# A change to a kernel

A Trainium2 kernel in Tile for eight cores. Each change is traced through the code before it is run; then its result is given, and at the end why.

## The inputs

From the reference program:

~~~python
D_MODEL = 2048
BATCH = 1
SEQ = 512
DEPTH = 1
CHUNK = 64
HEAD_DIM = 128
N_HEADS_SB = 8
N_HEADS_FOX = 8
W_SB = N_HEADS_SB * HEAD_DIM
W_FOX = N_HEADS_FOX * HEAD_DIM
MIX_WIDTH = W_SB + W_FOX
IN_COLS = 3 * W_SB + 3 * W_FOX + N_HEADS_FOX
D_FF = 4 * D_MODEL
Q_BLOCK = 128
EPS = 1e-6
kernel_name = "hybrid_stickbreaking_fox_block"
_drawn_inputs = setup_float32
def setup_float32(seed: int = 0) -> dict:
    key = jax.random.key(0)
    ks = jax.random.split(key, 12)
    f32 = jnp.float32
    x = jax.random.normal(ks[0], (BATCH, SEQ, D_MODEL), f32)
    g_attn = 1.0 + 0.05 * jax.random.normal(ks[1], (DEPTH, D_MODEL), f32)
    w_in = jax.random.normal(ks[2], (DEPTH, D_MODEL, IN_COLS), f32) * D_MODEL ** -0.5
    b_f = jax.random.uniform(ks[3], (DEPTH, N_HEADS_FOX), f32, 1.0, 4.0)
    g_out_sb = 1.0 + 0.05 * jax.random.normal(ks[4], (DEPTH, W_SB), f32)
    g_out_fox = 1.0 + 0.05 * jax.random.normal(ks[5], (DEPTH, W_FOX), f32)
    w_out = jax.random.normal(ks[6], (DEPTH, MIX_WIDTH, D_MODEL), f32) * MIX_WIDTH ** -0.5
    g_mlp = 1.0 + 0.05 * jax.random.normal(ks[7], (DEPTH, D_MODEL), f32)
    w_up = jax.random.normal(ks[8], (DEPTH, D_MODEL, D_FF), f32) * D_MODEL ** -0.5
    w_down = jax.random.normal(ks[9], (DEPTH, D_FF, D_MODEL), f32) * D_FF ** -0.5
    g_final = 1.0 + 0.05 * jax.random.normal(ks[10], (D_MODEL,), f32)
    return {"x": x, "g_attn": g_attn, "w_in": w_in, "b_f": b_f,
            "g_out_sb": g_out_sb, "g_out_fox": g_out_fox, "w_out": w_out,
            "g_mlp": g_mlp, "w_up": w_up, "w_down": w_down, "g_final": g_final}
def setup_float32(seed=0):
    import zlib
    import numpy as np
    out = dict(_drawn_inputs(seed))
    spreads = {}
    factors = {}
    for name, (base, spread) in spreads.items():
        noise = np.random.default_rng([zlib.crc32(name.encode()), seed]).standard_normal(out[name].shape)
        drawn = base * np.exp(spread * noise) if base else spread * noise
        out[name] = __import__('jax').numpy.asarray(drawn.astype(out[name].dtype))
    for name, factor in factors.items():
        out[name] = (out[name] * factor).astype(out[name].dtype)
    return out
def setup_inputs():
    return {k: jnp.asarray(v).astype(jnp.bfloat16) for k, v in setup_float32(0).items()}
~~~

## The kernel

This version passes the check below. Parts that the changes do not touch are left out, as marked.

~~~python
import numpy as np
from concourse import mybir, bass
BF = mybir.dt.bfloat16
F32 = mybir.dt.float32
ACT = mybir.ActivationFunctionType
OP = mybir.AluOpType
AX = mybir.AxisListType
EPS = 1e-6
SCALE = 128 ** -0.5
BIG = -1.0e30
SSP = 1
def input_shard_spec():
    a = ("core_a", "core_b", "hbm")
    return {"x": (None, None, a), "g_attn": (None, a), "w_up": (None, None, a), "w_down": (None, a, None)}
def kernel(tc, ins, outs):
    nc = tc.nc
    x, w_in, w_out = ins["x"], ins["w_in"], ins["w_out"]
    w_up, w_down = ins["w_up"], ins["w_down"]
    out = outs[0]
    G8 = [list(range(8))]
    sp_pid = nc.sync.partition_id()
    tab = np.zeros((128, 16), np.float32)
    for p in range(128):
        tab[p, p % 16] = 1.0
    tab_d = nc.inline_tensor(tab)
    from contextlib import ExitStack
    es = ExitStack()
    with es:
        cp = es.enter_context(tc.sbuf_pool(name="cp", bufs=1))
        wp = es.enter_context(tc.sbuf_pool(name="wp", bufs=1))
        rp = es.enter_context(tc.sbuf_pool(name="rp", bufs=1))
        sp = es.enter_context(tc.sbuf_pool(name="sp", bufs=2))
        pp = es.enter_context(tc.psum_pool(name="pp", bufs=1))
        def ps(shape, dt=F32):
            return pp.tile(shape, dt, tag="mm", name="mm", bufs=2)
        def pz(shape, dt=F32):
            return pp.tile(shape, dt, tag="pz", name="pz", bufs=4)
        def pt_(shape, dt=F32):
            return pp.tile(shape, dt, tag="pt", name="pt", bufs=2)
        nc.scalar.preload_act_table_set("natural_log_exp_and_others")
        es.enter_context(tc.manual_schedule(engines={mybir.EngineType.PE, mybir.EngineType.DVE, mybir.EngineType.Activation, mybir.EngineType.SP}))
        early = tc.sbuf_pool(name="early", bufs=1)
        ep = early.__enter__()
        xr = ep.tile([128, 4, 256], BF, name="xr")
        grow = cp.tile([34, 128], BF, name="grow")
        garow = cp.tile([2, 128], BF, name="garow")
        nc.scalar.dma_start(out=xr[:, 0:2, :], in_=x[0, 0:256, :].rearrange("(b t) d -> t b d", b=2))
        nc.scalar.dma_start(out=garow[:], in_=ins["g_attn"][0].rearrange("(k p) -> k p", p=128))
        nc.scalar.dma_start(out=xr[:, 2:4, :], in_=x[0, 256:512, :].rearrange("(b t) d -> t b d", b=2))
        nc.scalar.dma_start(out=grow[0:16, :], in_=ins["g_mlp"][0].rearrange("(k p) -> k p", p=128))
        nc.scalar.dma_start(out=grow[18:34, :], in_=ins["g_final"][:].rearrange("(k p) -> k p", p=128))
        sq = ep.tile([128, 4, 2, 128], BF, name="xsq")
        xg = ep.tile([128, 4, 2, 128], BF, name="xg")
        def load_w(dst, col, n=128, parts=1, sel=None):
            st = 16 // parts
            for a in range(0, 16, st) if sel is None else (sel * st,):
                nc.sync.dma_start(
                    out=dst[:, a:a + st, :],
                    in_=w_in[0, a * 128:(a + st) * 128, bass.ds(sp_pid * n + col, n)]
                    .rearrange("(k p) c -> p k c", p=128))
        wq_s = ep.tile([128, 16, 128], BF, name="wq_s")
        wk_s = ep.tile([128, 16, 128], BF, name="wk_s")
        wq_f = ep.tile([128, 16, 128], BF, name="wq_f")
        wk_f = ep.tile([128, 16, 128], BF, name="wk_f")
        wvf = ep.tile([128, 16, 129], BF, name="wvf")
        wvs = ep.tile([128, 16, 128], BF, name="wvs")
        load_w(wq_s[:], 0, parts=2, sel=0)
        load_w(wk_s[:], 1024, parts=2, sel=0)
        tabs = cp.tile([128, 16], F32, name="tabs")
        bfr = cp.tile([128, 1], BF, name="bfr")
        wo = wp.tile([128, 2, 2048], BF, name="wo")
        wu = [wp.tile([128, 16, 256], BF, name=f"wu{c}") for c in range(4)]
        def loads_2():
            load_w(wq_f[:], 3072, parts=2)
            load_w(wvf[:, :, 0:128], 5120)
            nc.sync.dma_start(out=grow[16:17, :], in_=ins["g_out_sb"][0:1, bass.ds(sp_pid * 128, 128)])
            nc.sync.dma_start(out=grow[17:18, :], in_=ins["g_out_fox"][0:1, bass.ds(sp_pid * 128, 128)])
            load_w(wvf[:, :, 128:129], 6144, 1)
            nc.sync.dma_start(out=bfr[:], in_=ins["b_f"][0, bass.ds(sp_pid, 1)].partition_broadcast(128))
            load_w(wk_f[:], 4096)
            load_w(wvs[:], 2048)
            nc.sync.dma_start(out=tabs[:], in_=tab_d[:])
            nc.sync.dma_start(out=wo[:, 0, :], in_=w_out[0, bass.ds(sp_pid * 128, 128), :])
            nc.sync.dma_start(out=wo[:, 1, :], in_=w_out[0, bass.ds(sp_pid * 128 + 1024, 128), :])
            for c in range(4):
                nc.sync.dma_start(out=wu[c][:], in_=w_up[0, :, c * 256:(c + 1) * 256].rearrange("(k p) c -> p k c", p=128))
        wz = cp.tile([128, 512], BF, name="wz")
        nc.vector.memset(wz[:], 0.0)
        g = nc.gpsimd
        ones = cp.tile([128, 128], BF, name="ones")
        g.memset(ones[:], 1.0)
        ident = cp.tile([128, 128], BF, name="ident")
        g.affine_select(out=ident[:], in_=ones[:], pattern=[[-1, 128]], compare_op=OP.is_equal,
                        fill=0.0, base=0, channel_multiplier=1)
        onesf = cp.tile([128, 128], F32, name="onesf")
        g.memset(onesf[:], 1.0)
        identf = cp.tile([128, 128], F32, name="identf")
        g.affine_select(out=identf[:], in_=onesf[:], pattern=[[-1, 128]], compare_op=OP.is_equal,
                        fill=0.0, base=0, channel_multiplier=1)
        epsb = cp.tile([128, 1], F32, name="epsb")
        g.memset(epsb[:], EPS)
        bf32 = cp.tile([128, 1], F32, name="bf32")
        esel = cp.tile([128, 16], BF, name="esel")
        def warm(n, w=512):
            if n:
                p = pt_([128, 512])
                for _ in range(n):
                    nc.tensor.matmul(p[:, 0:w], lhsT=wz[:, 0:128], rhs=wz[:, 0:w], start=True, stop=True)
        warm(5)
        gT = cp.tile([128, 2], F32, name="gT")
# ... lines 111 to 113 left out
        hh = [rp.tile([128, 2, 8, 16, 16], BF, name=f"hh{h}") for h in range(2)]
        xrT = cp.tile([128, 16, 64], BF, name="xrT")
        xraw = ep.tile([128, 8, 2, 4, 16], BF, name="xraw")
        hx = ep.tile([128, 4, 16, 128], BF, name="hx")
        ssr = ep.tile([SSP, 512], BF, name="ssr")
        ssg = ep.tile([8 * SSP, 512], BF, name="ssg")
        rB = ep.tile([128, 512], F32, name="rB")
        rC = cp.tile([128, 4], F32, name="rC")
        def hT(k, b0, b1):
            return hx[:, b0, k] if b1 == b0 + 1 else hx[:, b0:b1, k]
        def gather_x(cc):
            ps4 = []
            def gather(b):
                view = hx[:, b].rearrange("p (r a) t -> p r (a t)", r=8)
                inc = cc.remote_dma_broadcast_einops(view, xg[:, b].rearrange("p a t -> p (a t)"),
                                                     remote_sem=cc.sems[8 + b], repeat="R p f -> S p R f")
                cc.wait_inc(cc.sems[8 + b], inc, acquire=[view])
            for b in range(4):
                p = pz([128, 2, 128])
# ... lines 133 to 148 left out
            inc = cc.remote_dma_broadcast_einops(ssg[:], ssr[:], remote_sem=cc.sems[12], repeat="R p f -> S (R p) f")
            cc.wait_inc(cc.sems[12], inc, acquire=[ssg[:]])
            gather(2)
            gather(3)
# ... lines 153 to 160 left out
        def token_scales():
            p = pz([128, 512])
            nc.tensor.matmul(p[:], lhsT=ones[0:8 * SSP, :], rhs=ssg[:], start=True, stop=True)
            pc = pt_([128, 4])
            for b in range(4):
                nc.tensor.matmul(pc[:, b:b + 1], lhsT=ssg[:, b * 128:(b + 1) * 128], rhs=ones[0:8 * SSP, 0:1],
                                 start=(b == 0), stop=True, skip_group_check=True)
            for src, dst in ((p, rB), (pc, rC)):
                nc.scalar.activation(dst[:], src[:], ACT.Ln, bias=epsb[:], scale=1.0 / (2048 * SSP))
                nc.scalar.activation(dst[:], dst[:], ACT.Exp, scale=-0.5)
        def residual(cc):
            nc.scalar.copy(xraw[0:1, 0, 0, 0, 0:1], xraw[0:1, 0, 0, 0, 0:1])
            view = xrT[:].rearrange("p (r a) c -> p r (a c)", r=8)
            inc = cc.remote_dma_broadcast_einops(view, xraw[:].rearrange("p s a b t -> p s (a b t)"),
                                                 remote_sem=cc.sems[13], rearrange="R p S f -> S p R f")
            cc.wait_inc(cc.sems[13], inc, acquire=[view])
        gT2 = cp.tile([128, 34], F32, name="gT2")
        def gains2():
            gp2 = pt_([128, 64], BF)
            nc.tensor.transpose(gp2[:, 0:34], grow[:, :], ident[0:34, 0:34])
            nc.vector.tensor_copy(gT2[:], gp2[:, 0:34])
        qs = cp.tile([128, 512], BF, name="qs")
        ks = cp.tile([128, 512], BF, name="ks")
        qf = cp.tile([128, 512], BF, name="qf")
        kf = cp.tile([128, 512], BF, name="kf")
        vs = [cp.tile([128, 128], BF, name=f"vs{i}") for i in range(4)]
        vf = [cp.tile([128, 128], BF, name=f"vf{i}") for i in range(4)]
        fl = [cp.tile([128, 2], F32, name=f"fl{h}") for h in range(2)]
        def qkv_pair():
            pq, pk = ps([128, 512]), ps([128, 512])
            def part(p, w, k0, k1, b0, b1):
                for k in range(k0, k1):
                    nc.tensor.matmul(p[:, b0 * 128:b1 * 128], lhsT=w[:, k, :], rhs=hT(k, b0, b1),
                                     start=(k == 0 and b0 == 0), stop=True, skip_group_check=True)
# ... lines 195 to 203 left out
            nc.vector.tensor_tensor(out=ks[:], in0=pk[:], in1=rB[:], op=OP.mult)
        def qkv_qf(hook):
            p = ps([128, 512])
            for k in range(16):
                nc.tensor.matmul(p[:], lhsT=wq_f[:, k, :], rhs=hT(k, 0, 4), start=(k == 0), stop=(k == 15))
                if k == 7:
                    hook()
            yield
            nc.vector.scalar_tensor_tensor(out=qf[:], in0=p[:], scalar=SCALE, in1=rB[:], op0=OP.mult, op1=OP.mult)
        def qkv_kf(h):
            p = ps([128, 256])
            w = slice(h * 256, (h + 1) * 256)
            for k in range(16):
                nc.tensor.matmul(p[:], lhsT=wk_f[:, k, :], rhs=hT(k, 2 * h, 2 * h + 2), start=(k == 0), stop=(k == 15))
            yield
            nc.vector.tensor_tensor(out=kf[:, w], in0=p[:], in1=rB[:, w], op=OP.mult)
        def qkv_v(i, fox_side, act=False, bank=ps, hook=None):
            h, b = i // 2, i % 2
            n = 129 if fox_side else 128
# ... lines 223 to 237 left out
        crow = [cp.tile([128, 128], BF, name=f"crow{h}") for h in range(2)]
        chls = [cp.tile([128, 128], BF, name=f"chl{h}") for h in range(2)]
        for h in range(2):
            g.memset(chls[h][:], 0.0)
        def gates(h):
            ab = sp.tile([128, 2], F32, tag="g_ab", name="g_ab")
            nc.scalar.activation(ab[:], fl[h][:], ACT.Abs)
            e = sp.tile([128, 2], F32, tag="g_e", name="g_e")
            nc.scalar.activation(e[:], ab[:], ACT.Exp, scale=-1.0)
            l = sp.tile([128, 2], F32, tag="g_l", name="g_l")
            nc.scalar.activation(l[:], e[:], ACT.Ln, bias=1.0)
            yield
            lf = sp.tile([128, 2], F32, tag="g_lf", name="g_lf")
            nc.vector.scalar_tensor_tensor(out=lf[:], in0=fl[h][:], scalar=0.0, in1=l[:], op0=OP.min, op1=OP.subtract)
            hib = cp.tile([128, 2], BF, name=f"lfh{h}")
            nc.vector.tensor_copy(hib[:], lf[:])
            lob = cp.tile([128, 2], BF, name=f"lfl{h}")
# ... lines 255 to 271 left out
        mixT = cp.tile([128, 4, 2, 128], BF, name="mixT")
        def head_out(h, head, o, rs, bs=(0, 1)):
            n = len(bs)
            ss = sp.tile([128, n], F32, tag="hss", name="hss", bufs=4)
            for m, b in enumerate(bs):
                junk = sp.tile([128, 128], BF, tag="hj", name="hj")
                nc.scalar.activation(junk[:], o[:, m, :], ACT.Square, accum_out=ss[:, m:m + 1],
                                     **({} if rs is None else {"scale": rs[:, b:b + 1]}))
            lnv = sp.tile([128, n], F32, tag="hln", name="hln", bufs=4)
            nc.scalar.activation(lnv[:], ss[:], ACT.Ln, bias=epsb[:], scale=1.0 / 128)
            r = sp.tile([128, n], F32, tag="hr", name="hr", bufs=4)
            nc.scalar.activation(r[:], lnv[:], ACT.Exp, scale=-0.5)
            yield
            on = sp.tile([128, n, 128], BF, tag="on", name="on", bufs=4)
# ... lines 286 to 303 left out
        def sb(h):
# ... lines 305 to 320 left out
            def chain(jp):
                ab = sp.tile([128, 2, 256], F32, tag="ab", name="ab")
                nc.scalar.activation(ab[:], zp[jp][:], ACT.Abs)
                nc.scalar.activation(ab[:], ab[:], ACT.Exp, scale=-1.0)
                nc.scalar.activation(ab[:], ab[:], ACT.Ln, bias=1.0)
                abt[jp] = ab
            def split(jp):
                s = sp.tile([128, 2, 256], F32, tag="spl", name="spl")
                nc.vector.scalar_tensor_tensor(out=s[:], in0=zp[jp][:], scalar=0.0, in1=abt[jp][:], op0=OP.max, op1=OP.add)
                th = sp.tile([128, 2, 256], BF, tag="sphi", name="sphi", bufs=3)
                nc.vector.tensor_copy(th[:], s[:])
                tl = sp.tile([128, 2, 256], BF, tag="splo", name="splo", bufs=3)
                nc.vector.tensor_tensor(out=tl[:], in0=s[:], in1=th[:], op=OP.subtract)
                hi[jp] = th
                lo[jp] = tl
# ... lines 336 to 343 left out
            for jp in reversed(range(n2)):
# ... lines 345 to 356 left out
                a = sp.tile([128, 2, 256], BF, tag="aT", name="aT", bufs=3)
# ... lines 358 to 373 left out
        def fox(h):
            nm = sp.tile([128, 2], F32, tag="nm", name="nm")
            p = sp.tile([128, 2, 512], BF, tag="pf", name="pf")
            s = sp.tile([128, 2], F32, tag="psm", name="psm")
# ... lines 378 to 409 left out
            pT = sp.tile([128, 7, 128], BF, tag="pT", name="pT")
            for m0, m1 in ((0, 3), (3, 7)) if h else ((0, n),):
                nc.vector.tensor_copy(pT[:, m0:m1, :], tp[:, m0:m1, :])
            rs = sp.tile([128, 2], F32, tag="prs", name="prs")
# ... lines 414 to 416 left out
            for bs in groups:
# ... lines 418 to 425 left out
                if bs == (0,):
                    yield
        def fin_gen(gn):
            for _ in gn:
                pass
        rcv = [rp.tile([128, 2048], BF, name=f"rcv{b}") for b in range(4)]
        wT = [cp.tile([128, 16, 16], F32, name=f"wT{b}") for b in range(4)]
        ev2 = [cp.tile([128, 1], F32, name=f"ev2_{b}") for b in range(4)]
        def a2a(cc, sem, dst, src):
            inc = cc.remote_dma_broadcast_einops(dst[:], src[:], remote_sem=sem, rearrange="R (S t) f -> S (R t) f")
            cc.wait_inc(sem, inc, acquire=[dst[:]])
        def outproj(i, hook=None, act=(0, 2)):
            pt = sp.tile([128, 2048], BF, tag="part", name="part", bufs=2)
# ... lines 439 to 449 left out
            return pt
        def a2a_t(cc, sem, dst, src):
            inc = cc.remote_dma_broadcast_einops(dst[:].rearrange("p (r f) -> p r f", r=8), src, remote_sem=sem,
                                                 rearrange="R p S f -> S p R f")
            cc.wait_inc(sem, inc, acquire=[dst[:]])
        def rsum(dst, src, halves=2):
            d = dst[:].rearrange("p k t -> p (k t)")
            v = src[:].rearrange("p (r f) -> p f r", r=8)
            n = 256 // halves
            for a in range(halves):
                w = slice(a * n, (a + 1) * n)
                nc.vector.tensor_reduce(out=d[:, w], in_=v[:, w, :], axis=AX.X, op=OP.add)
        def outproj_t(cc, i, hook=None, act=(0, 2)):
            pt = sp.tile([128, 2048], BF, tag="part", name="part", bufs=2)
            pv = pt[:].rearrange("p (s k t) -> p s k t", s=8, k=16)
            for c in range(4):
                p = (ps, pz)[c % 2]([128, 4, 128])
                for k in range(4):
                    kk = c * 4 + k
                    for hd in range(2):
                        nc.tensor.matmul(p[:, k, :], lhsT=wo[:, hd, kk * 128:(kk + 1) * 128], rhs=mixT[:, i, hd, :],
                                         start=(k == 0 and hd == 0), stop=True, skip_group_check=True)
                o, src = pv[:, :, c * 4:c * 4 + 4, :], p[:].rearrange("p k (s t) -> p s k t", s=8)
                if c in act:
                    nc.scalar.activation(o, src, ACT.Copy)
                else:
                    nc.vector.tensor_copy(o, src)
                if hook is not None and c in hook:
                    hook[c]()
            a2a_t(cc, cc.sems[i], rcv[i], pt[:].rearrange("p (s f) -> p s f", s=8))
        def send(cc, i, pt):
            a2a(cc, cc.sems[i], rcv[i], pt)
        w3 = []
        def colsum(sq):
            part = sp.tile([128, 16], BF, tag="cs", name="cs")
            with nc.allow_low_precision(reason="16 squares per partial, 128 partials summed in f32"):
                nc.vector.tensor_reduce(out=part[:], in_=sq[:].rearrange("p k t -> p t k"), axis=AX.X, op=OP.add)
            return part
        def pick(gs):
            jk = sp.tile([128, 16], F32, tag="pj", name="pj")
            t = sp.tile([128, 1], F32, tag="pk", name="pk")
            nc.vector.tensor_tensor_reduce(out=jk[:], in0=gs, in1=tmask[:], scale=1.0, scalar=0.0, op0=OP.mult,
                                           op1=OP.add, accum_out=t[:])
            return t
        def bk(t):
            return t.unsqueeze(1).to_broadcast([128, 16, 16])
        def bt(t):
            return t.unsqueeze(2).to_broadcast([128, 16, 16])
        def mid(cc, i):
            h, b = i // 2, i % 2
            x1 = wT[i]
            if i < 2:
                y = pz([128, 16, 16])
                for k in range(16):
                    nc.tensor.matmul(y[:, k, :], lhsT=rcv[i][:, k * 128:(k + 1) * 128], rhs=esel[:],
                                     start=(k == 0), stop=True, skip_group_check=True)
            else:
                y = x1
                rsum(y, rcv[i])
            nc.vector.tensor_tensor(out=wT[i][:], in0=y[:], in1=xrT[:, :, i * 16:(i + 1) * 16], op=OP.add)
            xs = sp.tile([128, 16, 16], BF, tag="xs", name="xs")
            nc.vector.tensor_tensor(out=xs[:], in0=x1[:], in1=bt(gT2[:, 0:16]), op=OP.mult)
            inc = cc.remote_dma_broadcast_einops(hh[h][:, b].rearrange("p r k t -> p r (k t)"),
                                                 xs[:].rearrange("p k t -> p (k t)"),
                                                 remote_sem=cc.sems[4 + i], repeat="R p f -> S p R f")
            cc.wait_inc(cc.sems[4 + i], inc, acquire=[hh[h][:, b].rearrange("p r k t -> p r (k t)")])
            yield
            sq = sp.tile([128, 16, 16], F32, tag="sqf", name="sqf")
            nc.scalar.activation(sq[:], x1[:], ACT.Square)
            yield
            cs = colsum(sq)
            yield
            gs = pt_([128, 16])
            nc.tensor.matmul(gs[:], lhsT=ones[:], rhs=cs[:], start=True, stop=True)
            v = sp.tile([128, 16], F32, tag="v2", name="v2")
            nc.vector.tensor_scalar(out=v[:], in0=gs[:], scalar1=1.0 / 2048, scalar2=EPS, op0=OP.mult, op1=OP.add)
            nc.vector.tensor_tensor(out=wT[i][:], in0=x1[:], in1=bk(v[:]), op=OP.mult)
            vp = pick(v[:])
            nc.vector.scalar_tensor_tensor(out=ev2[i][:], in0=vp[:], scalar=EPS, in1=vp[:], op0=OP.mult, op1=OP.mult)
            if i == 3:
                for t in range(2):
                    w3.append(lp.tile([128, 16, 16], BF, name=f"w3_{t}"))
                nc.vector.tensor_copy(w3[0][:], wT[3][:])
                nc.vector.tensor_tensor(out=w3[1][:], in0=wT[3][:], in1=w3[0][:], op=OP.subtract)
        def up(h, u):
            for f in range(8):
                p = ps([128, 256])
                for k in range(16):
                    nc.tensor.matmul(p[:], lhsT=wu[f // 2][:, k, (f % 2) * 128:(f % 2 + 1) * 128],
                                     rhs=hh[h][:, :, :, k, :], start=(k == 0), stop=(k == 15))
                r = sp.tile([128, 256], BF, tag="ur", name="ur", bufs=3)
                nc.scalar.activation(r[:], p[:], ACT.Relu)
                t = lp.tile([128, 256], BF, tag="u", name="u", bufs=12)
                nc.vector.tensor_tensor(out=t[:], in0=r[:], in1=r[:], op=OP.mult)
                u.append(t)
                yield
        def down(cc, i, u, rcv2):
            b = i % 2
            pt = sp.tile([128, 2048], BF, tag="part", name="part", bufs=2)
            for c in range(4):
                p = ps([128, 512])
                for f in range(8):
                    nc.tensor.matmul(p[:], lhsT=u[f][:, b * 128:(b + 1) * 128], rhs=wd[c][:, f, :],
                                     start=(f == 0), stop=(f == 7))
                if c % 2 == 0:
                    nc.scalar.activation(pt[:, c * 512:(c + 1) * 512], p[:], ACT.Copy)
                else:
                    nc.vector.tensor_copy(pt[:, c * 512:(c + 1) * 512], p[:])
            a2a(cc, cc.sems[i], rcv2[i], pt)
        def down_t(cc, u, rcv2):
            pt = lp.tile([128, 2, 8, 16, 16], BF, name="part2")
            pv = pt[:].rearrange("p b s k t -> p k (b s) t")
            for c in range(8):
                p = ps([128, 2, 256])
                for k in range(2):
                    kk = c * 2 + k
                    for f in range(8):
                        nc.tensor.matmul(p[:, k, :], lhsT=wd[kk // 4][:, f, (kk % 4) * 128:(kk % 4 + 1) * 128], rhs=u[f][:],
                                         start=(k == 0 and f == 0), stop=(f == 7), skip_group_check=True)
                o, src = pv[:, c * 2:c * 2 + 2], p[:].rearrange("p k (q t) -> p k q t", t=16)
                if c % 2 == 0:
                    nc.scalar.activation(o, src, ACT.Copy)
                else:
                    nc.vector.tensor_copy(o, src)
            for b in range(2):
                a2a_t(cc, cc.sems[b], rcv2[b], pt[:, b].rearrange("p s k t -> p s (k t)"))
        def down_last(cc, i, u, rcv2, hook):
            b = i % 2
            pt = sp.tile([128, 2048], BF, tag="part", name="part", bufs=2)
            def a2a_part(lo, hi, sem):
                inc = cc.remote_dma_broadcast_einops(rcv2[i][:, lo:hi], pt[:, lo:hi], remote_sem=sem,
                                                     rearrange="R (S t) f -> S (R t) f")
                cc.wait_inc(sem, inc, acquire=[rcv2[i][:, lo:hi]])
            for c in range(9):
                lo, n = (c * 256, 256) if c < 7 else (1792 + (c - 7) * 128, 128)
                p = ps([128, n])
                w = slice(lo, lo + n)
                for f in range(8):
                    nc.tensor.matmul(p[:], lhsT=u[f][:, b * 128:(b + 1) * 128],
                                     rhs=wd[lo // 512][:, f, lo % 512:lo % 512 + n],
                                     start=(f == 0), stop=(f == 7))
                    if f == 3 and c + 0.5 in hook:
                        hook[c + 0.5]()
                if c in (1, 3, 5, 8):
                    nc.scalar.activation(pt[:, w], p[:], ACT.Copy)
                else:
                    nc.vector.tensor_copy(pt[:, w], p[:])
                if c == 3:
                    a2a_part(0, 1024, cc.sems[8])
                if c == 6:
                    a2a_part(1024, 1792, cc.sems[9])
                if c == 8:
                    a2a_part(1792, 2048, cc.sems[i])
                    nc.scalar.copy(fin[2][0:1, 0, 0:1], fin[2][0:1, 0, 0:1])
                    out_dma(nc.sync, 2, fin)
                if c in hook:
                    hook[c]()
        def out_dma(eng, i, fin, a=0, b=128):
            eng.dma_start(
                out=out[0, i * 128:(i + 1) * 128, :].rearrange("(r t) (c d) -> t c r d", r=8, c=8)[a // 8:b // 8],
                in_=fin[i][a:b])
        def final(cc, i, rcv2, fin, ks=((0, 16),)):
            single = len(ks) == 1
            sq = sp.tile([128, 16, 16], F32, tag="sqf", name="sqf")
            sg = lp.tile([128, 2, 16, 8], BF, tag="sg", name="sg", bufs=2)
            sgv = sg[:].rearrange("p a t c -> p c a t")
            dsum = i < 2
            yk = ks if single else ks + ks[-1:]
            ys = [] if dsum else [pz([128, k1 - k0, 16]) for k0, k1 in yk]
            if single:
                src = [lp.tile([128, 16, 16], F32, tag="xo", name="xo", bufs=2)]
            else:
                src = ys
                for (k0, k1), y in zip(yk, ys):
                    for t in range(2):
                        nc.tensor.matmul(y[:], lhsT=ident[:], rhs=w3[t][:, k0:k1], start=(t == 0), stop=True,
                                         skip_group_check=True)
                yield
            gs = None if single else pt_([128, 16])
            if not single:
                sqb = lp.tile([128, 16, 16], BF, tag="sqb", name="sqb", bufs=1)
                sql = lp.tile([128, 2, 16, 8], BF, tag="sql", name="sql", bufs=1)
                bias = lp.tile([128, 1], F32, tag="fbias", name="fbias", bufs=1)
            for n, (k0, k1) in enumerate(ks):
                if dsum:
                    y = src[0]
                    rsum(y, rcv2[i])
                else:
                    y = ys[n]
                for k in () if dsum else range(k0, k1):
                    nc.tensor.matmul(y[:, k - k0, :], lhsT=rcv2[i][:, k * 128:(k + 1) * 128], rhs=esel[:],
                                     start=(k == 0 and single), stop=True, skip_group_check=True)
                if not single and k1 == 16:
                    for k in range(k0, k1):
                        nc.tensor.matmul(ys[-1][:, k - k0, :], lhsT=rcv2[i][:, k * 128:(k + 1) * 128], rhs=esel[:],
                                         start=False, stop=True, skip_group_check=True)
                w = slice(k0, k1)
                if single:
                    nc.vector.tensor_tensor(out=src[0][:], in0=y[:], in1=wT[i][:], op=OP.add)
                elif k1 < 16:
                    nc.scalar.activation(sqb[:, w], y[:], ACT.Square)
                else:
                    nc.scalar.activation(sql[:], y[:].unsqueeze(3).to_broadcast([128, k1 - k0, 16, 8]), ACT.Square)
                nc.vector.tensor_tensor(out=sgv[:, k0 // 2:k1 // 2], in0=src[n if single or k1 < 16 else -1][:].rearrange("p (c a) t -> p c a t", a=2),
                                        in1=gT2[:, 18 + k0:18 + k1].rearrange("p (c a) -> p c a", a=2).unsqueeze(3)
                                        .to_broadcast([128, (k1 - k0) // 2, 2, 16]), op=OP.mult)
                if not single and n == 1:
                    for k in range(k1):
                        nc.tensor.matmul(gs[:], lhsT=ones[:], rhs=sqb[:, k, :], start=(k == 0), stop=(k == k1 - 1))
                    ms = pick(gs[:])
                    nc.vector.scalar_tensor_tensor(out=bias[:], in0=ms[:], scalar=1.0 / 2048, in1=ev2[i][:],
                                                   op0=OP.mult, op1=OP.add)
                if not single and k1 == 16:
                    gl = pt_([128, 1])
                    for k in range(2):
                        nc.tensor.matmul(gl[:], lhsT=sql[:, k].rearrange("p t c -> p (t c)"), rhs=ones[:, 0:1],
# ... lines 666 to 668 left out
            if single:
                yield
                nc.scalar.activation(sq[:], src[0][:], ACT.Square)
                cs = colsum(sq)
                yield
# ... lines 674 to 677 left out
            r = sp.tile([128, 1], F32, tag="rstd", name="rstd", bufs=4)
            if single:
                lnv = sp.tile([128, 1], F32, tag="lnv", name="lnv", bufs=4)
# ... lines 681 to 684 left out
            fo = sp.tile([128, 2, 128], BF, tag="fo", name="fo")
# ... lines 686 to 691 left out
            for n, (a, b) in enumerate(pieces):
                sem = cc.sems[4 + i] if n == 0 else cc.sems[9 + n]
                inc = cc.remote_dma_broadcast_einops(fin[i][a:b], fo[a:b].rearrange("p a d -> p (a d)"),
                                                     remote_sem=sem, repeat="R p f -> S p R f")
                cc.wait_inc(sem, inc, acquire=[fin[i][a:b]])
                if i != 2:
                    out_dma(nc.sync, i, fin, a, b)
        with tc.collective(replica_groups=G8, shared_outs=[t[:] for t in rcv] + [t[:] for t in hh] + [hx[:], ssg[:], xrT[:]], sems=14) as cc:
            gather_x(cc)
            zer = cp.tile([128, 512], BF, name="zer")
            g.memset(zer[:], 0.0)
            nones = cp.tile([128, 128], BF, name="nones")
            g.memset(nones[:], -1.0)
            ntx = cp.tile([128, 128], BF, name="ntx")
            g.affine_select(out=ntx[:], in_=nones[:], pattern=[[1, 128]], compare_op=OP.is_ge,
                            fill=0.0, base=0, channel_multiplier=-1)
            mq = cp.tile([128, 128], BF, name="mq")
            g.affine_select(out=mq[:], in_=zer[:, 0:128], pattern=[[-1, 128]], compare_op=OP.is_ge,
                            fill=BIG, base=0, channel_multiplier=1)
            negm = cp.tile([128, 2, 256], BF, name="negm")
            g.affine_select(out=negm[:], in_=zer[:].rearrange("p (a b) -> p a b", a=2), pattern=[[-128, 2], [1, 256]],
                            compare_op=OP.is_gt, fill=BIG, base=0, channel_multiplier=-1)
            ntri = cp.tile([128, 128], BF, name="ntri")
            g.affine_select(out=ntri[:], in_=nones[:], pattern=[[-1, 128]], compare_op=OP.is_ge,
                            fill=0.0, base=0, channel_multiplier=1)
            rsel = cp.tile([128, 2, 128], BF, name="rsel")
# ... lines 718 to 722 left out
            tmask = cp.tile([128, 16], F32, name="tmask")
# ... lines 724 to 732 left out
            qkv_pair()
            q0 = qkv_qf(lambda: (next(s0), next(s1)))
            next(q0)
            next(s0)
            fin_gen(q0)
            residual(cc)
            gains2()
            nc.scalar.copy(bf32[:], bfr[:])
            qkv_v(0, 1)
            qkv_v(1, 1, bank=pt_)
            next(ga)
            next(s1)
# ... lines 745 to 749 left out
            next(ga)
            fin_gen(k0)
            next(s1)
            qkv_v(2, 1, hook=lambda: fin_gen(ga))
            next(f0)
            next(f0)
            qkv_v(3, 1)
            next(s1)
            next(gb)
            next(gb)
            qkv_v(0, 0, True)
            next(f0)
            qkv_v(1, 0)
            next(gb)
            next(f0)
            next(s0)
            k1 = qkv_kf(1)
            next(k1)
            next(f0)
            next(s0)
            fin_gen(k1)
            fin_gen(gb)
            next(s1)
            nc.scalar.copy(esel[:], tabs[:])
            fin_gen(f0)
            fin_gen(s0)
            next(f1)
            next(f1)
            p0 = outproj(0, act=(2, 3))
            send(cc, 0, p0)
            qkv_v(2, 0)
            next(f1)
            next(s1)
            p1 = outproj(1, {0: lambda: next(f1), 1: lambda: next(s1), 2: lambda: next(f1)}, (0, 2, 3))
            send(cc, 1, p1)
            qkv_v(3, 0, True)
            next(s1)
            next(f1)
            next(f1)
            next(m0)
            next(s1)
            outproj_t(cc, 2, act=(0, 1, 2, 3), hook={0: lambda: (next(f1), next(s1)), 1: lambda: (next(m1), fin_gen(f1), fin_gen(s1))})
            next(m0)
            outproj_t(cc, 3)
            next(m0)
            next(m1)
            next(m1)
            early.__exit__(None, None, None)
            lp = es.enter_context(tc.sbuf_pool(name="lp", bufs=1))
            wd = [lp.tile([128, 8, 512], BF, name=f"wd{c}") for c in range(4)]
            fin = [lp.tile([128, 8, 256], BF, name=f"fin{b}") for b in range(4)]
            u0 = []
            g0 = up(0, u0)
            next(m2)
            next(g0)
            for c in range(4):
                nc.vector.tensor_copy(wd[c][0:1, 0, 0:1], ident[0:1, 0:1])
            for c in range(4):
                nc.sync.dma_start(out=wd[c][:], in_=w_down[0, :, c * 512:(c + 1) * 512].rearrange("(k p) c -> p k c", p=128))
            next(m2)
            next(g0)
            fin_gen(m0)
            fin_gen(m1)
            next(m2)
            next(m3)
            next(g0)
            next(g0)
            fin_gen(m2)
            next(m3)
            next(g0)
            next(m3)
            next(g0)
            next(g0)
            fin_gen(m3)
            fin_gen(g0)
        rcv2 = rcv
        with tc.collective(replica_groups=G8, shared_outs=[t[:] for t in rcv2] + [t[:] for t in fin], sems=13) as cc:
            down_t(cc, u0, rcv2)
            u1 = []
            g1 = up(1, u1)
            e0, e1, e2 = [final(cc, i, rcv2, fin) for i in range(3)]
            e3 = final(cc, 3, rcv2, fin, ((0, 8), (8, 14), (14, 16)))
            next(g1)
            next(e0)
            next(g1)
            next(g1)
            next(e0)
            next(g1)
            next(e0)
            next(e1)
            next(g1)
            fin_gen(e0)
            next(g1)
            next(e1)
            next(g1)
            next(e1)
            fin_gen(g1)
            fin_gen(e1)
            down(cc, 2, u1, rcv2)
            down_last(cc, 3, u1, rcv2, {2: lambda: (next(e2), next(e2)), 4.5: lambda: next(e2), 4: lambda: (fin_gen(e2), nc.scalar.preload_act_table_set("abs_reciprocal_sqrt_and_small"))})
            next(e3)
            next(e3)
            next(e3)
            next(e3)
            fin_gen(e3)
~~~

## The check

Each version is built for the chip and then run in the instruction-level simulator with its race detector on. The run must end, and the outputs must be finite and agree with the reference within bounds. A version can fail by a data race, a semaphore race, a deadlock, NaN or inf, wrong values, a read of memory that it has not written, or a refusal by the build. The simulator fills memory that was never written with NaN and refuses most reads of bytes that still belong to an earlier tile. Tile gives a tile its slot at its first write; tiles of one tag take their slots in the order in which the code first writes them, while other ready work may be reordered; a deadlock over slots is found when the kernel is built. The race detector takes semaphore waits and drains, with what follows from them, as order. Queue order serves between TensorE's matmuls and transposes, except in the row-tile case below; on another engine it does not order a compute instruction's write after an earlier compute instruction's read, whatever the distance. It also counts as data races, when nothing orders them, two engines on one PSUM bank and 32-partition quadrant, reads included; two matmuls from different row tiles of one tiling mode into one bank and quadrant; and two Pool instructions in which different Q7 cores both read or both write the same 16 partitions, the cores being counted from each operand's start partition. A wait on an engine's compute instruction covers its earlier compute instructions. Most reads of SBUF or PSUM bytes last written under another tensor's name are refused, padding included.

## Change 1, to the kernel above

~~~diff
--- before.py
+++ after.py
@@ -11,7 +11,7 @@
 SSP = 1
 def input_shard_spec():
     a = ("core_a", "core_b", "hbm")
-    return {"x": (None, None, a), "g_attn": (None, a), "w_up": (None, None, a), "w_down": (None, a, None)}
+    return {"x": (None, None, a), "g_attn": (None, a), "w_up": (None, None, a)}
 def kernel(tc, ins, outs):
     nc = tc.nc
     x, w_in, w_out = ins["x"], ins["w_in"], ins["w_out"]
@@ -527,10 +527,14 @@
             vp = pick(v[:])
             nc.vector.scalar_tensor_tensor(out=ev2[i][:], in0=vp[:], scalar=EPS, in1=vp[:], op0=OP.mult, op1=OP.mult)
             if i == 3:
-                for t in range(2):
-                    w3.append(lp.tile([128, 16, 16], BF, name=f"w3_{t}"))
-                nc.vector.tensor_copy(w3[0][:], wT[3][:])
-                nc.vector.tensor_tensor(out=w3[1][:], in0=wT[3][:], in1=w3[0][:], op=OP.subtract)
+                pv = pay.rearrange("p s q t -> p q s t")
+                w = [wT[3][:].rearrange("p (s a) t -> p a s t", a=2), pv[:, 0:2], pv[:, 2:4]]
+                for a in range(2):
+                    nc.vector.tensor_copy(w[1][:, a], w[0][:, a])
+                    nc.vector.tensor_tensor(out=w[2][:, a], in0=w[0][:, a], in1=w[1][:, a], op=OP.subtract)
+                vb = v[:].unsqueeze(1).to_broadcast([128, 8, 16])
+                nc.vector.tensor_copy(pv[:, 4], vb)
+                nc.vector.tensor_tensor(out=pv[:, 5], in0=vb, in1=pv[:, 4], op=OP.subtract)
         def up(h, u):
             for f in range(8):
                 p = ps([128, 256])
@@ -540,7 +544,16 @@
                 r = sp.tile([128, 256], BF, tag="ur", name="ur", bufs=3)
                 nc.scalar.activation(r[:], p[:], ACT.Relu)
                 t = lp.tile([128, 256], BF, tag="u", name="u", bufs=12)
-                nc.vector.tensor_tensor(out=t[:], in0=r[:], in1=r[:], op=OP.mult)
+                if h == 0:
+                    nc.vector.tensor_tensor(out=t[:], in0=r[:], in1=r[:], op=OP.mult)
+                else:
+                    nc.vector.tensor_tensor(out=t[:, 0:128], in0=r[:, 0:128], in1=r[:, 0:128], op=OP.mult)
+                    nc.vector.tensor_tensor(out=ub[:, f, :], in0=r[:, 128:256], in1=r[:, 128:256], op=OP.mult)
+                    if f % 2:
+                        c = f // 2
+                        nc.sync.dma_start(
+                            out=wu[c][:], in_=w_down[0, c * 2048:(c + 1) * 2048, bass.ds(sp_pid * 256, 256)]
+                            .rearrange("(k p) c -> p k c", p=128))
                 u.append(t)
                 yield
         def down(cc, i, u, rcv2):
@@ -557,7 +570,7 @@
                     nc.vector.tensor_copy(pt[:, c * 512:(c + 1) * 512], p[:])
             a2a(cc, cc.sems[i], rcv2[i], pt)
         def down_t(cc, u, rcv2):
-            pt = lp.tile([128, 2, 8, 16, 16], BF, name="part2")
+            pt = part2
             pv = pt[:].rearrange("p b s k t -> p k (b s) t")
             for c in range(8):
                 p = ps([128, 2, 256])
@@ -573,37 +586,69 @@
                     nc.vector.tensor_copy(o, src)
             for b in range(2):
                 a2a_t(cc, cc.sems[b], rcv2[b], pt[:, b].rearrange("p s k t -> p s (k t)"))
-        def down_last(cc, i, u, rcv2, hook):
-            b = i % 2
-            pt = sp.tile([128, 2048], BF, tag="part", name="part", bufs=2)
-            def a2a_part(lo, hi, sem):
-                inc = cc.remote_dma_broadcast_einops(rcv2[i][:, lo:hi], pt[:, lo:hi], remote_sem=sem,
-                                                     rearrange="R (S t) f -> S (R t) f")
-                cc.wait_inc(sem, inc, acquire=[rcv2[i][:, lo:hi]])
-            for c in range(9):
-                lo, n = (c * 256, 256) if c < 7 else (1792 + (c - 7) * 128, 128)
-                p = ps([128, n])
-                w = slice(lo, lo + n)
-                for f in range(8):
-                    nc.tensor.matmul(p[:], lhsT=u[f][:, b * 128:(b + 1) * 128],
-                                     rhs=wd[lo // 512][:, f, lo % 512:lo % 512 + n],
-                                     start=(f == 0), stop=(f == 7))
-                    if f == 3 and c + 0.5 in hook:
-                        hook[c + 0.5]()
-                if c in (1, 3, 5, 8):
-                    nc.scalar.activation(pt[:, w], p[:], ACT.Copy)
-                else:
-                    nc.vector.tensor_copy(pt[:, w], p[:])
-                if c == 3:
-                    a2a_part(0, 1024, cc.sems[8])
-                if c == 6:
-                    a2a_part(1024, 1792, cc.sems[9])
-                if c == 8:
-                    a2a_part(1792, 2048, cc.sems[i])
+        def gather_u(cc):
+            for j in range(2):
+                inc = cc.remote_dma_broadcast_einops(ug[j], ub[:, j * 4:(j + 1) * 4, :].rearrange("p f t -> p (f t)"),
+                                                     remote_sem=cc.sems[8 + j], repeat="R p f -> S p R f")
+                cc.wait_inc(cc.sems[8 + j], inc, acquire=[ug[j]])
+        def residual3(cc):
+            inc = cc.remote_dma_broadcast_einops(pr[:].rearrange("p r q t -> p r (q t)"),
+                                                 pay.rearrange("p s q t -> p s (q t)"),
+                                                 remote_sem=cc.sems[13], rearrange="R p S f -> S p R f")
+            cc.wait_inc(cc.sems[13], inc, acquire=[pr[:]])
+        def residual3_in():
+            nc.vector.tensor_copy(prc[:].rearrange("p q (r t) -> p q r t", r=8), pr[:].rearrange("p r q t -> p q r t"))
+            p = pt_([128, 1])
+            for t in range(2):
+                nc.tensor.matmul(p[:], lhsT=prc[:, 4 + t, :], rhs=ident[:, 0:1], start=(t == 0), stop=(t == 1))
+            vt = lp.tile([128, 1], F32, name="vt")
+            nc.vector.tensor_copy(vt[:], p[:])
+            nc.vector.scalar_tensor_tensor(out=ev3[:], in0=vt[:], scalar=EPS, in1=vt[:], op0=OP.mult, op1=OP.mult)
+        def down_last(cc, hook):
+            ss = lp.tile([128, 2], F32, name="ss")
+            junk = lp.tile([128, 128], BF, name="ssj")
+            fo = [lp.tile([128, 128], BF, name=f"fo3_{a}") for a in range(2)]
+            n = 0
+            for a in range(2):
+                w = slice(a * 128, (a + 1) * 128)
+                p = pz([128, 128])
+                for t in range(2):
+                    nc.tensor.matmul(p[:], lhsT=prc[:, 2 * t + a, :], rhs=ident[:], start=(t == 0), stop=False)
+                for j in range(2):
+                    for r in range(8):
+                        for f in range(4):
+                            kk = r * 8 + j * 4 + f
+                            nc.tensor.matmul(p[:], lhsT=ug[j][:, r, f * 128:(f + 1) * 128], rhs=wu[kk // 16][:, kk % 16, w],
+                                             start=False, stop=(j == 1 and r == 7 and f == 3))
+                            n += 1
+                            if n in hook:
+                                hook[n]()
+                nc.scalar.activation(junk[:], p[:], ACT.Square, accum_out=ss[:, a:a + 1])
+                if a:
                     nc.scalar.copy(fin[2][0:1, 0, 0:1], fin[2][0:1, 0, 0:1])
                     out_dma(nc.sync, 2, fin)
-                if c in hook:
-                    hook[c]()
+                    inc = cc.remote_dma_broadcast_einops(ssq[:], ss[:], remote_sem=cc.sems[12], repeat="R p f -> S p R f")
+                    cc.wait_inc(cc.sems[12], inc, acquire=[ssq[:]])
+                nc.vector.tensor_tensor(out=fo[a][:], in0=p[:], in1=gfb[:, w], op=OP.mult)
+                inc = cc.remote_dma_broadcast_einops(fin[3][:, :, w], fo[a][:], remote_sem=cc.sems[10 + a],
+                                                     repeat="R p f -> S p R f")
+                cc.wait_inc(cc.sems[10 + a], inc, acquire=[fin[3][:, :, w]])
+            tot = lp.tile([128, 1], F32, name="ss_tot")
+            nc.vector.tensor_reduce(out=tot[:], in_=ssq[:].rearrange("p r a -> p (r a)"), axis=AX.X, op=OP.add)
+            rt = lp.tile([128, 1], F32, name="ss_r")
+            nc.scalar.activation(rt[:], tot[:], ACT.Abs_reciprocal_sqrt, bias=ev3[:], scale=1.0 / 2048)
+            def scale(act, r0, r1, a):
+                o = fin[3][:, r0:r1, a * 128:(a + 1) * 128]
+                if act:
+                    nc.scalar.activation(o, o, ACT.Copy, scale=rt[:])
+                else:
+                    nc.vector.tensor_scalar(out=o, in0=o, scalar1=rt[:], scalar2=None, op0=OP.mult)
+            scale(False, 0, 4, 0)
+            scale(True, 4, 8, 0)
+            for q in (0, 2, 1, 3):
+                scale(q > 1, 2 * q, 2 * q + 2, 1)
+                nc.sync.dma_start(out=out[0, 384:512, q * 512:(q + 1) * 512],
+                                  in_=fin[3][:, 2 * q:2 * q + 2, :].rearrange("p r d -> p (r d)"))
         def out_dma(eng, i, fin, a=0, b=128):
             eng.dma_start(
                 out=out[0, i * 128:(i + 1) * 128, :].rearrange("(r t) (c d) -> t c r d", r=8, c=8)[a // 8:b // 8],
@@ -798,6 +843,15 @@
             lp = es.enter_context(tc.sbuf_pool(name="lp", bufs=1))
             wd = [lp.tile([128, 8, 512], BF, name=f"wd{c}") for c in range(4)]
             fin = [lp.tile([128, 8, 256], BF, name=f"fin{b}") for b in range(4)]
+            part2 = lp.tile([128, 2, 8, 16, 16], BF, name="part2")
+            ub = lp.tile([128, 8, 128], BF, name="ub")
+            pay = ub[:].rearrange("p f t -> p (f t)")[:, 0:768].rearrange("p (s q t) -> p s q t", s=8, q=6)
+            pr = lp.tile([128, 8, 6, 16], BF, name="pr")
+            prc = lp.tile([128, 6, 128], BF, name="prc")
+            gfb = lp.tile([128, 256], BF, name="gfb")
+            ssq = lp.tile([128, 8, 2], F32, name="ssq")
+            ev3 = lp.tile([128, 1], F32, name="ev3")
+            ug = [t[:].rearrange("p a s k t -> p (a s k t)").rearrange("p (r f) -> p r f", r=8) for t in (hh[0], part2)]
             u0 = []
             g0 = up(0, u0)
             next(m2)
@@ -805,7 +859,8 @@
             for c in range(4):
                 nc.vector.tensor_copy(wd[c][0:1, 0, 0:1], ident[0:1, 0:1])
             for c in range(4):
-                nc.sync.dma_start(out=wd[c][:], in_=w_down[0, :, c * 512:(c + 1) * 512].rearrange("(k p) c -> p k c", p=128))
+                nc.sync.dma_start(out=wd[c][:], in_=w_down[0, bass.ds(sp_pid * 1024, 1024), c * 512:(c + 1) * 512].rearrange("(k p) c -> p k c", p=128))
+            nc.sync.dma_start(out=gfb[:], in_=ins["g_final"][bass.ds(sp_pid * 256, 256)].partition_broadcast(128))
             next(m2)
             next(g0)
             fin_gen(m0)
@@ -823,12 +878,12 @@
             fin_gen(m3)
             fin_gen(g0)
         rcv2 = rcv
-        with tc.collective(replica_groups=G8, shared_outs=[t[:] for t in rcv2] + [t[:] for t in fin], sems=13) as cc:
+        with tc.collective(replica_groups=G8, shared_outs=[t[:] for t in rcv2] + [t[:] for t in fin] + [hh[0][:], part2[:], pr[:], ssq[:]], sems=14) as cc:
+            residual3(cc)
             down_t(cc, u0, rcv2)
             u1 = []
             g1 = up(1, u1)
             e0, e1, e2 = [final(cc, i, rcv2, fin) for i in range(3)]
-            e3 = final(cc, 3, rcv2, fin, ((0, 8), (8, 14), (14, 16)))
             next(g1)
             next(e0)
             next(g1)
@@ -845,10 +900,8 @@
             next(e1)
             fin_gen(g1)
             fin_gen(e1)
+            gather_u(cc)
             down(cc, 2, u1, rcv2)
-            down_last(cc, 3, u1, rcv2, {2: lambda: (next(e2), next(e2)), 4.5: lambda: next(e2), 4: lambda: (fin_gen(e2), nc.scalar.preload_act_table_set("abs_reciprocal_sqrt_and_small"))})
-            next(e3)
-            next(e3)
-            next(e3)
-            next(e3)
-            fin_gen(e3)
+            residual3_in()
+            down_last(cc, {50: lambda: next(e2), 58: lambda: next(e2), 72: lambda: next(e2),
+                           84: lambda: (fin_gen(e2), nc.scalar.preload_act_table_set("abs_reciprocal_sqrt_and_small"))})
~~~

### Trace

1. Diff inventory.
- `input_shard_spec`: `w_down` is no longer sharded; each core sees [1, 8192, 2048].
- `mid`, i == 3: the `w3` tiles go; `pay` (a view of `ub`) gets a high and a low bf16 part of `wT[3]` and of `v`.
- `up`, h == 1: halves go to `t[:, 0:128]` and `ub[:, f, :]`; after each odd f, `wu[f // 2]` is reloaded from `w_down`.
- `down_t`: `pt = part2`, the tile now made earlier.
- `down_last` is rewritten, with `gather_u`, `residual3`, `residual3_in`: sems 8 to 13, tags `pz` and `pt`.
- `lp` gets, among others, the new tiles `ub, pr, prc, gfb, ssq, ev3`, with `part2` now made beside them, and `ug` over `hh[0]` and `part2`.
- `wd` loads take rows by `sp_pid * 1024`; a `gfb` load is added.
- The second collective gets `hh[0], part2, pr, ssq` and 14 sems; the `final` for block 3 goes.

2. `w_down` indexing. `wd[c]` reads rows `sp_pid*1024` to +1024, the old shard if shard index and core id agree. `hx` is filled by rank from sharded `x` and multiplied by natural-order `w_in` rows, so rank and shard index agree. `w_in` columns and `w_out` rows already use `sp_pid` as the 0..7 index. Shape [128, 8, 512] is unchanged.

3. Residual payload. `pv` is [128, 6, 8, 16]. `w[0]` is `wT[3]` split k = 2s + a, so destination s gets its own columns 256s to 256s+255. q = 0, 1 are high parts and q = 2, 3 low parts. `vb` is [128, 8, 16] and fills q = 4, 5. On arrival `pr[p, r, q, t]` becomes `prc[p, q, (r t)]`. The matmul `lhsT=prc[:, 2*t+a, :], rhs=ident` gives [token, feature], with t = 0 high and t = 1 low. For `vt`, `rhs=ident[:, 0:1]` picks partition 0 of `v`, which the ones matmul made equal on all partitions. `ev3 = EPS*v*v` agrees with `ev2`.

4. Does `ub` get overwritten while `residual3` still sends `pay`? `pay` covers elements 0 to 767, thus f = 0..5. `residual3` is traced before `up(1)`, so Tile sees the send's read before the DVE write and makes the write wait. f = 6, 7 are first written by `up(1)`, before `gather_u` reads them.

5. `up(1)` trips. f = 0: writes `t[:, 0:128]`, `ub[:, 0]`. f = 1: the same, then the DMA into `wu[0]`, whose readers f = 0 and 1 are already traced. f = 7: `wu[3]`. The DMA waits on those matmuls. SP issues in program order; its waits are on PE work that does not depend on those SP transfers, so no cycle forms. The unwritten `t[:, 128:256]` is never read, as `down(cc, 2, ...)` has b = 0.

6. Last-block product. `ug[j][:, r, f*128:...]` is rank r's hidden tile j*4+f; `kk = r*8 + j*4 + f` runs 0 (r0, j0, f0) through, say, 37 (r4, j1, f1) to 63. `wu[kk // 16][:, kk % 16]` holds rows kk*128 of `w_down`, columns of this core. The first matmul per `a` starts, and only j = 1, r = 7, f = 3 stops. Tokens in `ub` are (r t) of block 3, as in `prc`.

7. Do hooks spoil the open group? n = 50, 58 fall in a = 0 and 72, 84 in a = 1. `e2` takes another `pz` slot and `pt` tiles; at most three of the four `pz` slots are in use. Different tiles have different banks, so starts there do not clear this group's bits. `e2` gets three `next` calls and a `fin_gen`, as before.

8. Is `hh[0]` free when peers write it? Its readers, `up(0)`, are complete in trace order before the second collective, which lists `hh[0][:]` among its shared outs.

9. Is `part2` free when a peer writes `ug[1]`? `down_t` writes and sends it after the collective opens, so its entry alone cannot order this. Rank r lands at flat r*512, so rank 1 hits b = 0, s = 2, 3, bytes bound for cores 2 and 3. In rank 1, `gather_u` j = 1 reads `ub` f = 4..7. The DVE order, fixed by `manual_schedule`, is: four `next(g1)`, with `rsum` of `rcv2[0]` after the first; then `rsum` of `rcv2[1]`; then f = 4. So every core's slices for rank 1 have landed.

10. That covers rank 1's slice, not yet core 2's. The further link is `cc.wait_inc(sem, inc, acquire=[fin[i][a:b]])` in `e0` and `e1`, traced before `gather_u`: `fin[0]` from core 2 is sent only after core 2 summed `rcv2[0]`, and likewise for `fin[1]`. If those waits stand on the queue that issues the gathers, the chain is complete. The printed lines do not name that queue, so a data race stays possible but is not shown.

11. Semaphores in the second collective: 0, 1 `down_t`; 2 `down`; 4, 5, 6 `final`; 8, 9 `gather_u`; 10, 11 `fo`; 12 `ssq`; 13 `residual3`. None shared, unless the left-out `pieces` lines in `final` give a block below 3 a second piece. Fourteen sems cover index 13.

12. Tail. `fo[a]` takes `p` (one PSUM input) times `gfb`, loaded from columns `sp_pid*256`. `ssq` gathers [128, 8, 2], and `tot` is the sum over 2048 columns. `rt = (tot/2048 + ev3)^-0.5` is per token. ACT and DVE scale disjoint parts of `fin[3]`; the output rows 384+p, columns q*512 match `fin[3][:, 2q:2q+2]`. `preload_act_table_set` follows `fin_gen(e2)`, so Ln/Exp are done; Square and Copy are cheap functions, a kind which the Trainium skill's ScalarE page places in every set, naming Copy but not Square. ACT's copy of `fin[2]` waits on sends at n = 84, before any core's ACT reaches that copy, so no cycle.

13. Space. `lp` grows by about 6.6 KB: `ub` 2048, `pr` and `prc` 1536 each, `gfb` 512, `fo3` 512, `ssj` 256, smalls. It loses about 2.1 KB: `w3` 1024, `sqb` and `sql` 512 each. The visible pools are wp 40960, rp 32768, cp 22816, sp 42944, lp 73184, together 212672 bytes against about 212992. Tiles in left-out lines cannot be added, so a refusal remains a real risk.

14. Weighing. No certain fault follows from the printed lines. Indices, token order, scaling and semaphore use agree. The riskiest new access is the remote write of `ug[1]` into `part2`; the line that closes it is the `rsum` of `rcv2[1]` ahead of f = 4, with the `fin` waits of `e0` and `e1`. SBUF space is the second risk. The forecast is a pass.

Verdict before the run: it passes the check (chance of passing: 68 in 100).

### Result

The version failed with a data race.

~~~text
concourse.bass_interp.WorkerRaceCondition: Worker process crashed during simulation: 1 (exit code 1), 3 (exit code 1), 5 (exit code 1), 6 (exit code 1), 7 (exit code 1), 8 (exit code 1)
Worker 1 raised bass_rust.RaceCondition: Multi-core race on part2_1107: prior op issued by core 0, current op issued by core 4 (detected on core 0)
WRITE(part2_1107) without proper synchronization with prior op READ(part2_1107) that updates DMAHOSTGEN2_88 to 80, but this WRITE only waited on DMAHOSTGEN2_88 >= 64. The prior op reads the source of core 0's remote-DMA group 18: 8 of 8 directions arrived; core 0 semaphore 102: arrival value 20, this WRITE is ordered after 16; core 3 semaphore 102: arrival value 22, this WRITE is ordered after 16; core 1 semaphore 102: arrival value 22, this WRITE is ordered after 16; core 4 semaphore 102: arrival value 20, this WRITE is ordered after 32; core 7 semaphore 102: arrival value 20, this WRITE is o [cut]
Prior Instruction I-1505 :  PL RemoteDMABroadcastHostgenTriggerAnt wait:S[DMAHOSTGEN2_88]>=64 out=[dt.bfloat16@rcv1_199_set:[[2048, 128], [1, 2048]]] in=[dt.bfloat16@part2_1107_set+2048:[[4096, 128], [1, 2048]]] contiguous_bytes=512 remote_sem=102 remote_sem_name=collective_1_88 local_sem_update=SyncUpdate(sync_type='semaphore', id=129, ant_name='DMAHOSTGEN2_88', update_mode='sem-add-imm', update_value=16, update_reg=None) src_stride_d=512 src_stride_i=262144 src_stride_j=0 dst_stride_s=512 dst_stride_i=262144 dst_stride_j=0 dim_i=128 dim_j=1 dst_shared=False cce=0 cce_dtype=0 replica_group_si [cut]
[cut]
~~~

## Trying a fix

Step 10 left this open. In the message, core 4's write to core 0's `part2` meets core 0's send of `part2` elements from 2048 into `rcv1`, the b = 1 send of `down_t`. The write is ordered after 32 on core 4's semaphore 102, through core 4's `rsum`, but only after 16 on those of cores 0 and 3, where the arrivals are 20 and 22; the list is cut. The change set this off by placing `ug[1]` over `part2`. `cc.wait_inc` on `fin[1]` executes nothing, and `gather_u` touches no `fin`. A repair can hold the gather until `fin[1]` has come from all cores, since each sends it after its `rsum` of `rcv2[1]`. A blocking wait there needs no further buffer; it covers `rcv2[0]` too, summed earlier on DVE.

~~~diff
--- before.py
+++ after.py
@@ -739,5 +739,5 @@
                 inc = cc.remote_dma_broadcast_einops(fin[i][a:b], fo[a:b].rearrange("p a d -> p (a d)"),
                                                      remote_sem=sem, repeat="R p f -> S p R f")
-                cc.wait_inc(sem, inc, acquire=[fin[i][a:b]])
+                cc.wait_inc(sem, inc, acquire=[fin[i][a:b]], block_collective=(i == 1))
                 if i != 2:
                     out_dma(nc.sync, i, fin, a, b)
~~~

Every direction of both `part2` sends now precedes a receiver's `rsum`, its `fin[1]` send, and the Pool wait ahead of `gather_u`. Each core sends `fin[1]` before waiting, and nothing needed for that send is traced after it, so no cycle forms. No space or semaphore is added. The left-out pieces for block 1 are likely a single one. The remaining risk is a second fault in the new tail that this race hid; a pass is more likely. Chance of passing: 77 in 100.

The patched version passed the check.

The run confirms that a blocking wait on `fin[1]` cures the fault for the check; the patched version was not run on a chip. It adds somewhat more order than needed: the Pool wait also holds the gather with `j = 0`, whose target `hh[0]` has no such readers, so that overlap with the arrival of `fin[1]` is given up. That block 1 has one piece stays a guess at left-out lines.

## Why change 1 failed

The deciding rule is settled from the tools' source: by default `cc.wait_inc` executes nothing and holds this core's later accesses of its `acquire` buffers, but does not itself hold a later send of the same collective that touches none of them; with `block_collective=True` it runs on Pool and holds the collective's later sends. Before the change nothing remote wrote `part2`: each core filled and sent its own. In this run the reported send had in fact arrived in all 8 directions, and `up(1)` lies between it and the gather.

On a chip. Nothing in the code orders core 4's write after core 0's read of the slices bound for cores 0 and 1; if the write came first on a chip, those cores would get wrong bytes (not run).

The trace in hindsight. Step 10 took the call for a wait that stands on some queue. It saw the gap, that arrival at the sending core says nothing about slices bound for other cores, and closed it on the condition that the `fin` waits stand on the gathers' queue. It left that condition open and called a race possible; step 14 dropped the condition. The printed reader of `fin[0]` and `fin[1]` is `out_dma` on `nc.sync`, while `gather_u` reads only `ub` and writes `hh[0]` and `part2`. Comparing its operands with the acquire list would have shown that the announced waits do not hold it.

Step 9 proved only arrival at the sending core, and step 14 cited it, with the `fin` waits, as the closing line.

Step 13's space risk did not come about: the failing version built, and the patched version adds no tile.

To carry over. When a gather is redirected into a buffer that earlier sends to all cores still read, check for each sender which of those sends it overwrites and whether it has proof that all their receivers, not just itself or those of the overwritten slices, got their data, or that the sends' local semaphore (here `DMAHOSTGEN2_88`) has reached its value. Within one collective, do not take an announced wait that does not block as proof for a send that touches none of its `acquire` buffers and is not ordered after an instruction that does.
